# A change to a kernel

A Trainium2 kernel in raw Bass. Each change is traced through the code before it is run; then its result is given, and at the end why.

## The inputs

From the reference program:

~~~python
D_MODEL = 1024
BATCH = 1
SEQ = 256
DEPTH = 2
DEC_BATCH = 8
DEC_SEQ = 4
PAST_LEN = 256
PAGE_SIZE = 128
NSA_HEADS = 8
NSA_KV_HEADS = 2
NSA_GROUP = NSA_HEADS // NSA_KV_HEADS
HEAD_DIM = 64
NSA_WIDTH = NSA_HEADS * HEAD_DIM
KV_WIDTH = NSA_KV_HEADS * HEAD_DIM
CMP_BLOCK = 32
CMP_STRIDE = 16
CMP_HIDDEN = 128
SEL_BLOCK = 64
SEL_TOP_N = 16
SEL_FORCE = 1e4
WINDOW = 512
WIN_Q_BLOCK = 128
SEL_Q_BLOCK = 64
REL_BUCKETS = 32
REL_MAX_DIST = 128
M_HEADS = 4
M_HEAD_DIM = 128
M_WIDTH = M_HEADS * M_HEAD_DIM
CONV_W = 4
M_CHUNK = 64
D_FF = 2816
N_EXPERTS = 8
TOP_K = 2
MOE_BLOCK = 128
EPS = 1e-6
IN_WIDTHS = (NSA_WIDTH, KV_WIDTH, KV_WIDTH, KV_WIDTH, KV_WIDTH, KV_WIDTH, KV_WIDTH, 3 * NSA_HEADS, M_WIDTH, M_WIDTH, 2 * M_HEADS, D_MODEL, D_MODEL)
IN_COLS = NSA_WIDTH + 6 * KV_WIDTH + 3 * NSA_HEADS + 2 * M_WIDTH + 2 * M_HEADS + 2 * D_MODEL
kernel_name = 'nsa_mlstm_gated_hybrid_step'
~~~

The reference program's inputs, by name, type and shape:

~~~text
x_prompt: float32 [1, 256, 1024]
x_sample: float32 [8, 4, 1024]
cache_cmp_kv: float32 [2, 20, 128, 2, 2, 64]
cache_slc_kv: float32 [2, 20, 128, 2, 2, 64]
cache_win_kv: float32 [2, 8, 256, 2, 2, 64]
state_mlstm_C: float32 [2, 8, 4, 128, 128]
state_mlstm_n: float32 [2, 8, 4, 128]
state_mlstm_m: float32 [2, 8, 4]
state_mlstm_conv: float32 [2, 8, 3, 512]
page_table: int32 [8, 2]
rel_bias_table: float32 [32, 8]
norm_mix: float32 [2, 1024]
norm_ffn: float32 [2, 1024]
norm_final: float32 [1024]
w_in: float32 [2, 1024, 4384]
cmp_pe: float32 [2, 2, 32, 64]
cmp_w1: float32 [2, 2, 32, 64, 128]
cmp_w2: float32 [2, 2, 128, 64]
m_conv_w: float32 [2, 4, 512]
m_conv_b: float32 [2, 512]
m_qkv: float32 [2, 3, 4, 128, 128]
m_gate_bias: float32 [2, 2, 4]
m_norm: float32 [2, 512]
w_up_a: float32 [2, 512, 1024]
w_up_b: float32 [2, 512, 1024]
w_out: float32 [2, 1024, 1024]
ffn_w1: float32 [1, 1024, 2816]
ffn_w3: float32 [1, 1024, 2816]
ffn_w2: float32 [1, 2816, 1024]
moe_router: float32 [1, 1024, 8]
moe_w1: float32 [1, 8, 1024, 2816]
moe_w3: float32 [1, 8, 1024, 2816]
moe_w2: float32 [1, 8, 2816, 1024]
~~~

## The kernel

This version passes the check below. Parts that the changes do not touch are left out, as marked.

~~~python
from contextlib import ExitStack
import numpy as np
import concourse.bass as bass
from concourse import mybir
ALU = mybir.AluOpType
ACT = mybir.ActivationFunctionType
F32 = mybir.dt.float32
I32 = mybir.dt.int32
F32R = mybir.dt.float32r
AX = mybir.AxisListType
P = 128
D = 1024
KD = D // P
# ... lines 14 to 16 left out
N = T + NS
# ... lines 18 to 47 left out
def constants():
# ... lines 49 to 59 left out
    put("ones", np.ones((P, P)))
# ... lines 61 to 65 left out
    start = np.ones(N)
# ... lines 67 to 71 left out
    put("cvalid", np.stack([r >= 31, np.ones(P)], axis=1))
# ... lines 73 to 79 left out
    put("valid", np.stack([np.ones(P), np.ones(P), r < NS], axis=1))
# ... lines 81 to 121 left out
    def __init__(self, sem, per, first=0, n=None):
        self.sem, self.per, self.first, self.n = sem, per, first, per if n is None else n
    def at(self, l, k=None):
        return l * self.per + self.first + (self.n if k is None else k)
# ... lines 126 to 128 left out
def build(nc, a, outs):
    with ExitStack() as ctx:
# ... lines 131 to 140 left out
        def take(n, at=None):
# ... lines 142 to 153 left out
        hT = take(KD * N).rearrange("p (k n) -> p k n", k=KD)
# ... lines 155 to 182 left out
        xsq = take(KD * N, X_at + 2316).rearrange("p (k n) -> p k n", k=KD)
# ... lines 184 to 249 left out
        at = [RAW_AT]
# ... lines 251 to 264 left out
        at = [RAW_AT]
# ... lines 266 to 274 left out
        yg = [t.rearrange("p k n -> p (k n)")[:, 0:2 * D].rearrange("p (r c) -> p r c", r=2) for t in (hT, xT, hT)]
# ... lines 276 to 287 left out
        sq_out = [t.rearrange("p k n -> p (k n)")[:, 0:D] for t in (hT, xT)]
# ... lines 289 to 298 left out
        destf, gate2 = (rtake(6).rearrange("p (m r) -> p m r", m=3) for _ in range(2))
        nbB = rtake(P)
        gmx, gsum, fss, frs, rsd = (rtake(3) for _ in range(5))
        fsq = rtake(6).rearrange("p (m i) -> p m i", m=3)
        rel, gother = rtake(6), rtake(6)
        nbase, warm = rtake(1), rtake(1)
        Gl, Gr = (xin[:, i * 3 * P:(i + 1) * 3 * P].rearrange("p (m s) -> p m s", m=3) for i in range(2))
        GlT = rtake(N)
        cnt, nblk, estart, eend, nb2 = (rtake(1) for _ in range(5))
        ge1, ge2, Mw, off = (rtake(NITEM) for _ in range(4))
        desti = nc.alloc_sbuf_tensor_at("slots", [P, 6], I32, offset=BASE + 4 * TOT + 128)
        cvec = small[:, 0:2]
        nm = small[:, 2:6].rearrange("p (i r) -> p i r", i=2)
        sums = small[:, 6:10].rearrange("p (i r) -> p i r", i=2)
        gg = small[:, 10:14].rearrange("p (i r) -> p i r", i=2)
        cmx = small[:, 14:22]
        csm = small[:, 22:30]
        m0c = small[:, 30:38]
        snm = small[:, 38:41]
        ssm = small[:, 41:44]
        sgg = small[:, 44:47]
        dn = small[:, 48:51]
        dn2 = small[:, 52:55]
        dn3 = small[:, 56:59]
        mout = small[:, 60:69]
        warm_m = small[:, 69:70]
        gns = take(72).rearrange("p (m c) -> p m c", m=3)
        router = take(KD * NE).rearrange("p (k e) -> p k e", k=KD)
        ps = ctx.enter_context(nc.psum_tensor("ps", [P, 8, 512], F32))
        scr = nc.dram_tensor("bias_scratch", (H, WB), F32)
        gscr = nc.dram_tensor("gate_scratch", (2, NS, 24), F32)
        scr, gscr = scr.ap(), gscr.ap()
        xd = nc.dram_tensor("token_slots", (NITEM * P, D), F32).ap()
        def ev(name, per=1):
            return Event(ctx.enter_context(nc.semaphore(name)), per)
        wl = [ev(f"weights_in_{s}", 10) for s in range(3)]
        s_setup, w8_st, hank = ev("setup_in", 16 * 14).steps(80, 16, 128)
        s_xin = ev("x_in")
        y_st = ev("y_st", 16 * 3)
        pt_in, st_cmp = ev("pages_in"), ev("st_cmp", 16)
# ... lines 339 to 345 stand in the diff
        xg_ev, q_ev, kv_ev, u_ev, cst_ev, uc_d, if_ev, qz_ev = ev("mixer_vector", 26).steps(8, 4, 6, 4, 1, 1, 1, 1)
        cv_ev, gs_ev, o_ev, uc_a, ct_a, kt_ev, lf_a, lf_a2, row_a, hid_ev, kc_a = ev("mixer_scalar", 19).steps(
            1, 1, 4, 1, 5, 1, 1, 1, 1, 2, 1)
        lf_d, ct_d, lf_d2, row_d, c_ev, mqk_ev, hidr_ev, kc_d = ev("compress_vector", 19).steps(1, 4, 1, 1, 2, 8, 1, 1)
        cs_pe, cx_d, cx_a, cx_n, cx_t, pct_ev = (ev("cs_pe", 2), ev("cx_sub", 2), ev("cx_exp", 2), ev("cx_norm", 2),
                                                 ev("cx_tr", 2), ev("pct_ev", 2))
        s_pe, sa_ev, nm_ev, ex_ev, p_ev, t_pe, pt_ev, pv_pe, on_ev = (
            ev("scores_pe", 16), ev("scores_taken", 16), ev("rowmax", 16), ev("probs", 16), ev("probs_gated", 16),
            ev("probsT_pe", 16), ev("probsT_ev", 16), ev("pv_pe", 16), ev("on_ev", 2))
        sw_in = ev("past_in", 28 * 16)
        skt_pe, skt_a, skt_d = ev("skt_pe", 8), ev("skt_evA", 4), ev("skt_evD", 4)
        ss_pe, sadd, snm_ev, sex_ev, sps_ev, st_pe, spt_ev, spv_pe, son_ev = (
            ev("s_scores_pe", 2), ev("s_taken", 2), ev("s_max", 2), ev("s_probs", 2), ev("s_gated", 2),
            ev("s_probsT", 2), ev("s_probsT_ev", 2), ev("s_pv_pe", 2), ev("s_on_ev", 2))
        gsS_st, gsS_in = ev("sample_gates", 32).steps(16, 16)
        m0_in, c0_in, n0_in = ev("m0_in", 16), ev("c0_in", 16), ev("n0_in", 16)
        rt_pe, vt_pe = ev("mlstm_in_tensor", 7).steps(1, 6)
        rt_ev, wcb_ev, vt_ev = ev("mlstm_in_scalar", 5).steps(1, 1, 3)
        ktk_ev = ev("ktok_ev", 3)
        mz_ev = ev("mqz_ev")
        mb_pe, md_ev, me_ev, ma_ev, num_pe, mh_ev = (ev("mb_pe", 4), ev("md_ev", 4), ev("me_ev", 4), ev("ma_ev", 4),
                                                    ev("num_pe", 4), ev("mh_ev", 4))
        cp_pe, om_pe, no_pe = ev("mlstm_out_tensor", 6).steps(1, 4, 1)
        var2_ev, hn_ev, om_ev = ev("mlstm_out_vector", 9).steps(1, 4, 4)
        cp_ev, ms_ev, sd2_ev, no_ev = ev("mlstm_out_scalar", 4).steps(1, 1, 1, 1)
        cn_pe, cn_ev = ev("state_tensor", 4), ev("state_vector", 4)
        vz_ev, cs_ev = ev("vz_ev", 4), ev("c0_scaled", 4)
        gt_pe, gt_ev = ev("channel_gate_pe", 16), ev("channel_gate_ev", 16)
        fa_pe, f_pe, wo_pe = ev("merge_tensor", 24).steps(8, 8, 8)
        fa_ev, f_ev, wo_ev = ev("merge_vector", 24).steps(8, 8, 8)
        st_kv, st_state = ev("st_kv", 16 * 12), ev("st_state", 16 * 8)
        st_win = ev("st_win", 16)
        ff_pe, ff_a, ff_sil, ff_m, ff_h, ff_g = (ev("ff_pe", 22), ev("ff_scaled", 22), ev("ff_silu", 22), ev("ff_mult", 22), ev("ff_high", 22),
                                           ev("ff_low", 22))
        f_in = [ev(f"ffn_in_{i}") for i in range(NFRAW)]
        f_hi, f_lo, hh_ev, hl_ev = ev("ffn_unit_high", 34), ev("ffn_unit_low", 34), ev("rows_high_ev", KD), ev("rows_low_ev", KD)
        fy_pe, fy_ev = ev("fy_pe", 16), ev("fy_ev", 8)
        def fy_at(d):
            return fy_pe.at(0, 4 * (d // 2) + 3 + d % 2)
        def ffn_used(u):
            if u < 22:
                return ff_pe.sem, ff_pe.at(0, 2 * (u // 2) + 2)
            d, part = (u - 22) // 3, (u - 22) % 3
            return fy_pe.sem, fy_pe.at(0, 4 * d + (1, 2, 4)[part])
# ... lines 390 to 412 left out
        ident, ones, rev = c("ident"), c("ones"), c("rev")
# ... lines 414 to 441 left out
        def _(sp):
# ... lines 443 to 464 left out
            def mixer_chunk(l, j):
# ... lines 466 to 469 left out
                if j in cols:
# ... lines 471 to 475 left out
                    elif j == 4:
# ... lines 477 to 481 left out
                elif j == 5:
                    put(s, split(pslot(s, 32, P), a["cmp_w1"][l].rearrange("v (j p) e -> p (v j) e", p=P), (0, 11, 22, 32)))
                elif j == 6:
# ... lines 485 to 487 left out
            def half_chunk(l, name):
# ... lines 489 to 497 left out
                elif kind == "G":
# ... lines 499 to 511 left out
            for l in range(2):
# ... lines 513 to 528 left out
                if l == 0:
# ... lines 530 to 532 left out
                    for u in range(34):
# ... lines 534 to 536 left out
                        elif u == 3:
                            sp.wait_ge(wo_pe.sem, wo_pe.at(0, 4))
                        elif u >= NFRAW:
# ... lines 540 to 544 left out
                        else:
                            (d, part) = ((u - 22) // 3, (u - 22) % 3)
                            f0, f1 = FPART[part], FPART[part + 1]
# ... lines 548 to 575 left out
                    unit(0, "A", 0, 3, 3)
                    sp.wait_ge(st_kv.sem, st_kv.at(1))
                    sp.wait_ge(st_state.sem, st_state.at(1))
                    wf = a["vecs"][V_FFN + 8:V_FFN + 9, :]
                    sp.dma_start(wffn, bass.AP(wf.tensor, wf.offset, [[0, P], [1, D]])).then_inc(wf_in.sem, 16)
                    sp.wait_ge(wo_pe.sem, wo_pe.at(1, 4))
                    unit(0, "A", 0, 2, 2)
                    sp.wait_ge(wo_pe.sem, wo_pe.at(1, 6))
                    unit(0, "A", 1, 0, 4)
                    sp.wait_ge(wo_pe.sem, wo_pe.at(1, 8))
                    unit(0, "A", 1, 1, 5)
                    gf = a["vecs"][V_FIN:V_FIN + 1, :]
                    sp.dma_start(gfin, bass.AP(gf.tensor, gf.offset, [[0, P], [1, D]])).then_inc(gf_in.sem, 16)
                    sp.wait_ge(items.sem, items.at(0))
                    n1 = sp.value_load(itemi[0:1, NITEM + 1:NITEM + 2], min_val=1, max_val=NITEM - 1)
                    with sp.Fori(0, n1) as w:
                        e0 = sp.value_load(itemi[0:1, bass.ds(w, 1)], min_val=0, max_val=NE - 1)
                        e1 = sp.value_load(itemi[0:1, bass.ds(w + 1, 1)], min_val=0, max_val=NE - 1)
                        for i in range(NB_U):
                            u = i + AHEAD
                            kind, ch, j = BODY[u % NB_U]
                            sp.wait_ge(used.sem, NB_U * w + u + 7)
                            sp.sem_inc(asked.sem, 1)
                            unit(e1 if (kind, ch) == ("A", 0) or u >= NB_U else e0, kind, ch, j, (LEAD + u) % NRAW)
                    e0 = sp.value_load(itemi[0:1, bass.ds(n1, 1)], min_val=0, max_val=NE - 1)
                    for u in range(AHEAD, len(LAST)):
                        kind, ch, j = LAST[u]
                        sp.wait_ge(used.sem, NB_U * n1 + u + 7)
                        sp.sem_inc(asked.sem, 1)
                        unit(e0, kind, ch, j, (LEAD + u) % NRAW)
            for m in range(2):
                sp.wait_ge(fo_d.sem, fo_d.at(0, m + 1))
                sp.dma_start(outs["y_p"][0, m * P:m * P + P, :], xo[:, m, :]).then_inc(y_st.sem, 16)
            sp.wait_ge(fo_d.sem, fo_d.at(0, 3))
            sp.dma_start(outs["y_s"].rearrange("b t c -> (b t) c"), xo[0:NS, 2, :]).then_inc(y_st.sem, 16)
            sp.wait_ge(y_st.sem, y_st.at(0))
        @block.tensor
        def _(pe):
            def mm(out, lhsT, rhs, start=True, stop=True):
                return nc.tensor.matmul(out, lhsT, rhs, start=start, stop=stop)
# ... lines 616 to 628 stand in the diff
            m.then_inc(w8_pe.sem, 1)
            tr(ps[:, 2, 0:P], vrow[:, 0:P])
            tr(ps[:, 2, P:P + 24], vrow[0:24, P:2 * P]).then_inc(vt_pe0.sem, 1)
            pe.wait_ge(w8_ev.sem, w8_ev.at(0))
            rs = c("rowsel").rearrange("p (t r) -> p t r", t=TS)
            for t in range(TS):
                mm(ps[:, 3, 0:PAST], rs[0:H, t, :], w8[0:H, 3 - t:3 - t + PAST], t == 0, t == TS - 1)
            for t in range(TS):
                new = w8[0:H, DIM0 - t:DIM0 - t + TS]
                new = bass.AP(new.tensor, new.offset, [new.ap[0], [0, NB], [1, TS]])
                mm(ps[:, 3, PAST:N], rs[0:H, t, :], new, t == 0, t == TS - 1)
            for t in range(TS):
                m = mm(ps[:, 3, N:N + NC_BLK], rs[0:H, t, :], w8[0:H, 34 - t:34 - t + 16 * 14 + 1:16], t == 0, t == TS - 1)
            m.then_inc(bp1_pe.sem, 1)
            pe.wait_ge(s_xin.sem, s_xin.at(0, 80))
            for k in range(KD):
                if k >= 4:
                    pe.wait_ge(xt_ev.sem, xt_ev.at(0, k - 3))
                b = 4 + k % 4
                for m in range(3):
                    i = tr(ps[:, b, m * P:m * P + ROWS[m]], xtok[0:ROWS[m], m, k * P:k * P + P])
                i.then_inc(xt_pe.sem, 1)
            pe.wait_ge(hank.sem, hank.at(0))
            pe.wait_ge(xt_ev.sem, xt_ev.at(0, 8))
            for i in range(4):
                m = mm(ps[:, 4 + i, :], rev, Lh[:, 2 * i:2 * i + 2, 0:T])
            m.then_inc(bp1_pe.sem, 1)
            pe.wait_ge(bp_ev.sem, bp_ev.at(0, 1))
            for q in range(hq):
                m = mm(ps[:, 3, 256 * q:256 * q + 120], rev, Lh[:, :, 159 - P * q:159 - P * q + 225:16])
            m.then_inc(bp1_pe.sem, 1)
            for l in range(2):
                if l == 0:
                    pe.wait_ge(bp_ev.sem, bp_ev.at(0))
                    pe.wait_ge(vt_ev0.sem, vt_ev0.at(0))
                else:
                    pe.wait_ge(fy_ev.sem, fy_ev.at(0))
# ... lines 666 to 677 stand in the diff
                    m = tr(ps[:, 7, h * 24:h * 24 + 24], cvp[0:24, h * P:h * P + P])
                m.then_inc(cv_pe.sem, 1)
                for f in range(2):
                    pe.wait_ge(wl[(1 + f) % 3].sem, mixer_in(l, 1 + f))
                    w = pslot(1 + f, KD, KV_HALF)
                    for m in range(3):
                        b = (4 + 3 * f + m) % 8
                        if b < 2:
                            pe.wait_ge(q_ev.sem, q_ev.at(l, b + 1))
                        elif b == 7:
                            pe.wait_ge(cv_ev.sem, cv_ev.at(l))
                        for k in range(KD):
                            if f == 0 and m == 0:
                                pe.wait_ge(h_ev.sem, h_ev.at(2 * l, k + 1))
                            i = mm(ps[0:ROWS[m], b, 0:KV_HALF], hT[:, k, m * P:m * P + ROWS[m]], w[:, k, :], k == 0, k == KD - 1)
                        i.then_inc(kv_pe.sem, 1)
                pe.wait_ge(wl[0].sem, mixer_in(l, 3))
                w = pslot(0, KD, 512)
                for h in range(MH):
                    if h < 2:
                        pe.wait_ge(q_ev.sem, q_ev.at(l, 3 + h))
                    else:
                        pe.wait_ge(kv_ev.sem, kv_ev.at(l, h - 1))
                    for k in range(KD):
                        m = mm(ps[:, 2 + h, 0:N], w[:, k, h * P:h * P + P], hT[:, k, :], k == 0, k == KD - 1)
                    m.then_inc(u_pe.sem, 1)
                pe.wait_ge(wl[1].sem, mixer_in(l, 4))
                w = pslot(1, KD, 548)
                for h in range(MH):
                    pe.wait_ge(kv_ev.sem, kv_ev.at(l, 3 + h))
                    for k in range(KD):
                        m = mm(ps[:, (6 + h) % 8, 0:N], w[:, k, h * P:h * P + P], hT[:, k, :], k == 0, k == KD - 1)
                    m.then_inc(o_pe.sem, 1)
                pe.wait_ge(u_ev.sem, u_ev.at(l))
                for k in range(KD):
                    m = mm(ps[0:36, 2, 0:N], w[:, k, 512:548], hT[:, k, :], k == 0, k == KD - 1)
                m.then_inc(if_pe.sem, 1)
                pe.wait_ge(cmp_in.sem, cmp_in.at(l))
                for s in range(9):
                    if s >= 2:
# ... lines 718 to 763 left out
                def gate_tile(n, bank, part=None):
# ... lines 765 to 767 left out
                    if n >= 2 and part != 1:
                        pe.wait_ge(gt_ev.sem, gt_ev.at(l, n - 1))
                    for k in range(KD) if part is None else range(4 * part, 4 * part + 4):
                        m = mm(ps[:, bank, 0:N], w[:, k, (d % 2) * P:(d % 2) * P + P], hT[:, k, :], k == 0, k == KD - 1)
                    if part != 0:
# ... lines 773 to 854 left out
                def sample_values(t, bank, gate, gate_bank):
                    pe.wait_ge(spt_ev.sem, spt_ev.at(l, t + 1))
                    mm(ps[:, bank, 0:P], VcS[0:64, t, :], PTn[0:64, 2 * P:3 * P], True, False)
                    for b in range(4):
                        for r in range(2):
                            for g in range(2):
                                mm(ps[:, bank, 32 * b:32 * b + 32], swV[:, r, b, g, :], PTs[:, r, g, 32 * b:32 * b + 32],
                                   False, False)
                            gate_part(gate, gate_bank, 2 * b + r)
                    for r in range(2):
                        x = 384 + 256 * r
                        m = mm(ps[:, bank, 0:P], kv[0:NS, 2, x:x + P], PTn[0:NS, r * P:r * P + P], False, r == 1)
                    m.then_inc(spv_pe.sem, 1)
                def gate_part(n, bank, k):
# ... lines 869 to 873 left out
                    m = mm(ps[:, bank, 0:N], w[:, k, (d % 2) * P:(d % 2) * P + P], hT[:, k, :], k == 0, k == KD - 1)
# ... lines 875 to 931 left out
                def up_half(x, d, bank):
# ... lines 933 to 935 left out
                    for k in range(4):
                        m = mm(ps[:, bank, 0:N], w[:, 4 * x + k, (d % 2) * P:(d % 2) * P + P], src[:, k, :], k == 0, k == 3)
# ... lines 938 to 987 left out
                    if h == 3:
                        pe.wait_ge(fa_ev.sem, fa_ev.at(l, 7))
                    for m in range(3):
                        i = tr(ps[:, OM_BANK[h], m * P:m * P + ROWS[m]], hm[0:ROWS[m], m, h, :])
                    i.then_inc(om_pe.sem, 1)
                pe.wait_ge(fa_ev.sem, fa_ev.at(l))
                pe.wait_ge(om_ev.sem, om_ev.at(l))
                for d in range(8):
                    if d >= 2:
                        pe.wait_ge(f_ev.sem, f_ev.at(l, d - 1))
                    up_half(1, d, 5 - d % 2)
                    if d in (0, 2, 4):
                        state_update(1 + d // 2)
                    if d == 6:
                        pe.wait_ge(cn_ev.sem, cn_ev.at(l))
                        tr(ps[0:NS, 3, 0:P], C0[:, :, :, 128:129].rearrange("p b h e -> p (b h e)"))
                        tr(ps[0:MH, 3, P:2 * P], Cp[:, :, 128:129].rearrange("p h e -> p (h e)"))
                        for h in range(MH):
                            m = tr(ps[0:27, 6, h * P:h * P + P], cstage[:, h, :])
                        m.then_inc(no_pe.sem, 1)
                pe.wait_ge(f_ev.sem, f_ev.at(l))
                pe.wait_ge(no_ev.sem, no_ev.at(l))
                def by_tokens(k):
                    pe.wait_ge(wo_ev.sem, wo_ev.at(1, k + 1))
                    for m in range(3):
                        n = ROWS[m]
                        i = tr(ps[0:n, 2 + 2 * m + k // 4, (k % 4) * P:(k % 4) * P + P], xT[:, k, m * P:m * P + n])
                    if k % 4 == 3:
                        i.then_inc(xt2_pe.sem, 1)
                    i = mm(ps[64:72, 6, 0:N], router[:, k, :], xT[:, k, :], k == 0, k == KD - 1)
                    if k == KD - 1:
                        i.then_inc(lgt_pe.sem, 1)
                for d in range(8):
                    sem, at, w = in_of(f"W{d // 2}", l)
                    pe.wait_ge(sem, at)
                    if d >= 4 and l == 0:
                        pe.wait_ge(wo_ev.sem, wo_ev.at(l, d - 3))
                    if d >= 2 and l == 1:
                        pe.wait_ge(wo_ev.sem, wo_ev.at(l, d - 1))
                    b = d % 4 if l == 0 else d % 2
# ... lines 1028 to 1036 stand in the diff
                        mm(o, wh, xh, first, False)
                        mm(o, wh, xl, False, False)
                        return mm(o, wlo, xh, False, last)
                    for f in range(22):
                        b = 1 + 2 * (f % 3)
                        if f >= 3:
                            pe.wait_ge(ff_m.sem, ff_m.at(0, f - 2))
                        for x in range(2):
                            u = f - f % 2 + x
                            wh, wlo = (t.rearrange("p (k x) -> p k x", k=KD)[:, :, (f % 2) * P:(f % 2) * P + P]
                                       for t in (fhi[u % NFHI], flow[u % NFRAW]))
                            if f % 2 == 0:
                                pe.wait_ge(f_lo.sem, f_lo.at(0, u + 1))
                            if f < 2:
                                pe.wait_ge(wo_ev.sem, wo_ev.at(0, 6 + x if f == 0 else 8))
                            for k in range(KD):
                                if f == 0 and x == 0:
                                    pe.wait_ge(hl_ev.sem, hl_ev.at(0, k + 1))
# ... lines 1055 to 1061 stand in the diff
                            pe.wait_ge(fy_ev.sem, fy_ev.at(0, d - 2))
                        for part in range(3):
                            u = 22 + 3 * (d // 2) + part
                            f0, f1 = FPART[part], FPART[part + 1]
                            pe.wait_ge(f_lo.sem, f_lo.at(0, u + 1))
                            if d == 0:
                                pe.wait_ge(ff_g.sem, ff_g.at(0, f1))
                            for i in range(2):
                                wh, wlo = (t[:, 0:256 * (f1 - f0)].rearrange("p (f x) -> p f x", x=256)[:, :, i * P:i * P + P]
                                           for t in (fhi[u % NFHI], flow[u % NFRAW]))
                                for f in range(f0, f1):
                                    m = triple(ps[:, YBANK[(d + i) % 4], 0:N], wh[:, f - f0, :], wlo[:, f - f0, :],
# ... lines 1074 to 1081 stand in the diff
                    pe.sem_inc(used.sem, 8)
                    pe.wait_ge(lgt_d.sem, lgt_d.at(0))
                    for m in range(3):
                        i = nc.tensor.transpose(ps[0:ROWS[m], 0, 320 + 8 * m:328 + 8 * m], srow[64:72, m * P:m * P + ROWS[m]],
                                                ident[64:72, 64:72])
                    i.then_inc(lg_pe.sem, 1)
                    pe.wait_ge(xt2_ev.sem, xt2_ev.at(0))
                    pe.wait_ge(sel_d.sem, sel_d.at(0))
                    for m in range(3):
                        n = ROWS[m]
                        for j in range(m):
                            mm(ps[0:n, 6, 64 + 8 * m:72 + 8 * m], ones[:, 0:n], sel[:, j, :], j == 0, False)
                        mm(ps[0:n, 6, 64 + 8 * m:72 + 8 * m], c("tri")[0:n, 0:n], sel[0:n, m, :], m == 0, True)
                    for m in range(3):
                        i = mm(ps[0:NE, 6, 96:97], sel[0:ROWS[m], m, :], ones[0:ROWS[m], 0:1], m == 0, m == 2)
                    i.then_inc(pos_pe.sem, 1)
                    pe.wait_ge(x0_d.sem, x0_d.at(0))
                    for k in range(KD):
                        for m in range(3):
                            n = ROWS[m]
                            i = mm(ps[:, 4 + k // 4, (k % 4) * P:(k % 4) * P + P], h2[0:n, m, k * P:k * P + P], Sel0[0:n, m, :],
                                   m == 0, m == 2)
                    i.then_inc(x_pe.sem, 1)
                    pe.wait_ge(pos_d.sem, pos_d.at(0))
                    mm(ps[0:NE, 6, 100:101], c("etri")[0:NE, :], nblk[0:NE, :])
                    for m in range(3):
                        mm(ps[0:ROWS[m], 6, 104 + 8 * m:112 + 8 * m], nbB[0:NE, 0:ROWS[m]], c("etri")[0:NE, :])
                    mm(ps[:, 6, 148:149], nbB[0:NE, :], ones[0:NE, 0:1]).then_inc(nb_pe.sem, 1)
                    def turn_item():
                        for k in range(KD):
                            i = tr(ps[:, 4 + k // 4, (k % 4) * P:(k % 4) * P + P], xin[:, k * P:k * P + P])
                        i.then_inc(x_pe.sem, 1)
                    def product(o, xh, xl, wh, wlo, first, last):
                        mm(o, xh, wh, first, False)
                        mm(o, xh, wlo, False, False)
                        return mm(o, xl, wh, False, last)
                    def up(c, j, g):
                        n = 2 * CHW[c]
                        wh, wlo = (t[:, 0:2 * n].rearrange("p (k n) -> p k n", k=2) for t in (Wh[g % 3], Wl[g % NRAW]))
                        for i in range(2):
# ... lines 1122 to 1141 left out
                    def item(w, units):
                        turn_gated(w, 0)
                        for u, (kind, c, j) in enumerate(units):
# ... lines 1145 to 1148 left out
                            elif (kind, c, j) == ("C", 2, 0):
# ... lines 1150 to 1164 left out
                    for j in range(LEAD):
                        pe.wait_ge(lo.sem, j + 1)
                        up(0, j, j)
                        if j == 0:
                            pe.wait_ge(nb_d.sem, nb_d.at(0))
                            mm(ps[0:1, 6, 128:128 + NITEM], c("eidx")[0:NE, :], Mw[0:NE, :])
                            mm(ps[0:1, 6, 128 + NITEM:129 + NITEM], nblk[0:NE, :], ones[0:NE, 0:1]).then_inc(it_pe.sem, 1)
# ... lines 1172 to 1185 left out
        def _(act):
# ... lines 1187 to 1190 left out
            def norm(idx, done=None, k0=0):
                if done is None:
                    act.wait_ge(xt_ev.sem, xt_ev.at(0, 8))
                for k in range(k0, KD):
                    if done is not None:
                        act.wait_ge(done.sem, done.at(idx // 2 if idx % 2 else 0, k + 1))
                    fn(hT[:, k, :], xT[:, k, :], ACT.Square).then_inc(sq_ev.sem, 1)
                act.wait_ge(var_ev.sem, var_ev.at(idx))
                fn(srow, srow, ACT.Sqrt).then_inc(sd_ev.sem, 1)
                act.wait_ge(cv_pe.sem, cv_pe.at(idx // 2))
                copy(uext[:, :, T + 3:UE].rearrange("p h (b x) -> p h b x", b=NB)[:, :, :, 0:3],
                     ps[:, 7, 0:96].rearrange("p (h b x) -> p h b x", h=MH, b=NB)).then_inc(cv_ev.sem, 1)
# ... lines 1203 to 1207 left out
            for l in range(2):
                if l == 0:
                    fn(warm_m, c("eps"), ACT.Sqrt)
                norm(2 * l, fy_ev if l == 1 else None, 6 * l)
# ... lines 1212 to 1245 left out
                def gate_tanh(n, bank):
                    x, d = GATE_TILES[n]
                    act.wait_ge(gt_pe.sem, gt_pe.at(l, n + 1))
                    fn(gsig[d // 4][:, x, d % 4, :], ps[:, bank, 0:N], ACT.Tanh, scale=0.5).then_inc(gt_ev.sem, 1)
# ... lines 1250 to 1348 left out
                if l == 0:
# ... lines 1350 to 1358 left out
                    for k in range(KD):
                        act.wait_ge(h_ev.sem, h_ev.at(1, k + 1))
                        copy(hTh[k], hT[:, k, :]).then_inc(hh_ev.sem, 1)
                        act.wait_ge(wo_ev.sem, wo_ev.at(0, k + 1))
                        fn(xsq[:, k, :], xT[:, k, :], ACT.Square).then_inc(sq_ev.sem, 1)
# ... lines 1364 to 1367 left out
                    act.wait_ge(var_ev.sem, var_ev.at(1))
                    fn(srow, srow, ACT.Sqrt).then_inc(sd_ev.sem, 1)
# ... lines 1370 to 1381 left out
                    for u in range(26, 34):
# ... lines 1383 to 1385 left out
                        if u in (28, 31, 33):
                            for k in (2 * ((u - 26) // 3), 2 * ((u - 26) // 3) + 1):
                                act.wait_ge(fy_ev.sem, fy_ev.at(0, k + 1))
                                fn(hT[:, k, :], xT[:, k, :], ACT.Square).then_inc(sq_ev.sem, 1)
                else:
# ... lines 1391 to 1464 left out
                    def square_rows(i):
                        for m in range(3):
                            n = ROWS[m]
                            e = fn(hT.rearrange("p k n -> p (k n)")[0:n, 512 * m:512 * m + 512], ps[0:n, 2 + 2 * m + i, :],
# ... lines 1469 to 1485 left out
                    act.wait_ge(fsum_d.sem, fsum_d.at(0))
                    fn(rsd, rsd, ACT.Sqrt, scale=1.0 / D, bias=c("eps")).then_inc(rsd_a.sem, 1)
                    act.wait_ge(lgx_d.sem, lgx_d.at(0))
                    fn(gx[:, :, :], gx[:, :, :], ACT.Exp).then_inc(lgx_a.sem, 1)
                    item_high(0)
                    high_first(3)
                    act.wait_ge(items.sem, items.at(0))
                    n1 = act.value_load(itemi[0:1, NITEM + 1:NITEM + 2], min_val=1, max_val=NITEM - 1)
                    for u in range(2):
                        b = (LEAD + u) % NRAW
                        act.wait_ge(raw_in[b].sem, landed(BODY, u))
                        act.wait_ge(used.sem, u + 10)
                        copy(Wh[(LEAD + u) % 3], raw[b]).then_inc(hi.sem, 1)
                    act.wait_ge(used.sem, 12)
                    fn(sl[:, 0:CHW[0]], ab_ps[:, 0:CHW[0]], ACT.Silu).then_inc(m_sil.sem, 1)
                    act.wait_ge(raw_in[0].sem, landed(BODY, 2))
                    act.wait_ge(used.sem, 12)
                    copy(Wh[0], raw[0]).then_inc(hi.sem, 1)
                    with act.Fori(0, n1) as w:
                        item(w, BODY)
                    item(n1, LAST)
            def final_std(m):
                n = ROWS[m]
                act.wait_ge(fa_d.sem, fa_d.at(0, m + 1))
                fn(fss[0:n, m:m + 1], fss[0:n, m:m + 1], ACT.Sqrt, scale=1.0 / D, bias=c("eps")[0:n, :]).then_inc(fr_a.sem, 1)
            for m in range(3):
                n = ROWS[m]
                for i in range(2):
                    act.wait_ge(fx_d.sem, fx_d.at(0, 2 * m + i + 1))
                    fn(sq_out[m % 2][0:n, 512 * i:512 * i + 512], x2[0:n, m, 512 * i:512 * i + 512], ACT.Square,
                       accum_out=fsq[0:n, m, i:i + 1]).then_inc(fs_a.sem, 1)
                if m >= 1:
                    final_std(m - 1)
            final_std(2)
        @block.vector
        def _(dve):
            V = nc.vector
            def tt(out, x, y, op):
                return V.tensor_tensor(out, x, y, op)
            def bc(x, n):
# ... lines 1526 to 1532 stand in the diff
                V.reciprocal(srow, srow)
                dve.drain()
                for k in range(KD):
                    V.scalar_tensor_tensor(out=hT[:, k, :], in0=xT[:, k, :], scalar=vT[:, col + k:col + k + 1],
                                               in1=srow, op0=ALU.mult, op1=ALU.mult).then_inc(h_ev.sem, 1)
            dve.wait_ge(w8_pe.sem, w8_pe.at(0))
            for i in range(2):
                m = tt(w8[0:H, 272 * i:272 * i + 272], ps[0:H, i, 0:272], c("future")[0:H, 272 * i:272 * i + 272], ALU.add)
            m.then_inc(w8_ev.sem, 1)
            V.memset(ssum[:, :, :], 1.0)
            V.memset(R, 0.0)
            V.memset(Qz[:, :, :], 0.0)
            dve.wait_ge(bp1_pe.sem, bp1_pe.at(0))
            own = c("own").rearrange("p (m x) -> p m x", m=2)
            for t in range(2):
                V.tensor_copy(biasS[:, t, 0:PAST], ps[:, 3, 0:PAST])
                tt(biasS[:, t, PAST:N], ps[:, 3, PAST:N], own[:, t, :], ALU.add)
            V.tensor_copy(biasSc, ps[:, 3, N:N + NC_BLK]).then_inc(bp_ev.sem, 1)
            dve.wait_ge(bp2_pe.sem, bp2_pe.at(0))
            V.tensor_copy(biasP[:, :, :].rearrange("p (i h) x -> p i (h x)", i=4), ps[:, 4:8, :]).then_inc(bp_ev.sem, 1)
            dve.wait_ge(bp3_pe.sem, bp3_pe.at(0))
            for q in range(2):
                m = V.tensor_copy(biasC[:, q, :, :], ps[:, 3, 256 * q:256 * q + 120].rearrange("p (h n) -> p h n", h=H))
            m.then_inc(bp_ev.sem, 1)
            dve.wait_ge(s_xin.sem, s_xin.at(0, 80))
            dve.wait_ge(vt_ev0.sem, vt_ev0.at(0))
            tt(router[:, :, :], router[:, :, :], rep(vT[:, V_FFN + 8:V_FFN + 16], NE), ALU.mult)
            def rows_weighted(l, k):
                V.tensor_scalar(xg[:, k, :], xT[:, k, :], vT[:, V_MIX + 8 * l + k:V_MIX + 8 * l + k + 1], None, ALU.mult
                                ).then_inc(xg_ev.sem, 1)
            for l in range(2):
                dve.wait_ge(vt_ev0.sem, vt_ev0.at(0))
                if l == 0:
                    for k in range(KD):
                        dve.wait_ge(xt_ev.sem, xt_ev.at(0, k + 1))
                        rows_weighted(0, k)
                norm(2 * l, V_MIX + 8 * l)
                for g in range(G):
                    dve.wait_ge(q_pe.sem, q_pe.at(l, g + 1))
                    V.scalar_tensor_tensor(out=qT[:, g, :], in0=ps[:, g, 0:N], scalar=HD ** -0.5, in1=srow,
# ... lines 1573 to 1837 left out
                    tt(hm[0:NS, 2, h, :], hm[0:NS, 2, h, :], bc(ssi[0:NS, 2, h:h + 1], MD), ALU.mult).then_inc(hn_ev.sem, 1)
                gate_a(6)
                gate_a(7)
                dve.wait_ge(o_ev.sem, o_ev.at(l))
                for h in range(MH):
                    dve.wait_ge(om_pe.sem, om_pe.at(l, h + 1))
                    V.scalar_tensor_tensor(out=omT[:, h, :], in0=ps[:, OM_BANK[h], 0:N],
                                           scalar=vT[:, V_MN + 4 * l + h:V_MN + 4 * l + h + 1],
                                           in1=oT[:, h, :], op0=ALU.mult, op1=ALU.mult).then_inc(om_ev.sem, 1)
                state_added(0)
                for d in range(8):
                    dve.wait_ge(f_pe.sem, f_pe.at(l, d + 1))
                    x = gsig[d // 4][:, :, d % 4, :]
                    V.scalar_tensor_tensor(out=x[:, 1, :], in0=x[:, 1, :], scalar=1.0, in1=ps[:, 5 - d % 2, 0:N],
                                           op0=ALU.add, op1=ALU.mult)
                    dve.drain()
                    tt(merged[:, d, :], x[:, 0, :], x[:, 1, :], ALU.add).then_inc(f_ev.sem, 1)
                    if d in (0, 2, 4):
                        state_added(1 + d // 2)
                def lowest(g, n):
                    tt(Wl[g % NRAW][:, 0:n], raw[g % NRAW][:, 0:n], Wh[g % 3][:, 0:n].bitcast(F32), ALU.subtract
                       ).then_inc(lo.sem, 1)
                def unit_low(u):
                    dve.wait_ge(f_hi.sem, f_hi.at(0, u + 1))
                    n = FU if u < 22 else 256 * (FPART[(u - 22) % 3 + 1] - FPART[(u - 22) % 3])
                    tt(flow[u % NFRAW][:, 0:n], fraw[u % NFRAW][:, 0:n], fhi[u % NFHI][:, 0:n].bitcast(F32), ALU.subtract
                       ).then_inc(f_lo.sem, 1)
                def rows_low(k):
                    dve.wait_ge(hh_ev.sem, hh_ev.at(0, k + 1))
                    tt(hTl[k], hT[:, k, :], hTh[k].bitcast(F32), ALU.subtract).then_inc(hl_ev.sem, 1)
                if l == 0:
                    dve.wait_ge(st_kv.sem, st_kv.at(0))
                for d in range(8):
                    dve.wait_ge(wo_pe.sem, wo_pe.at(l, d + 1))
                    b = d % 4 if l == 0 else d % 2
                    V.scalar_tensor_tensor(out=xT[:, d, :], in0=ps[:, b, 0:N], scalar=0.5, in1=xT[:, d, :],
                                           op0=ALU.mult, op1=ALU.add).then_inc(wo_ev.sem, 1)
                    if l == 0:
                        dve.drain()
                        V.tensor_scalar(hT[:, d, :], xT[:, d, :], vT[:, V_FFN + d:V_FFN + d + 1], None, ALU.mult
# ... lines 1878 to 1883 stand in the diff
                        dve.wait_ge(hi.sem, d // 2 - 1)
                        lowest(d // 2 - 2, UW)
# ... lines 1886 to 1891 stand in the diff
                    V.reciprocal(srow, srow)
                    dve.wait_ge(st_state.sem, st_state.at(0))
                    dve.drain()
                    unit_low(2)
                    unit_low(3)
                    for f in range(24):
                        if 1 <= f < 23:
                            t = f - 1
                            b = 1 + 2 * (t % 3)
                            dve.wait_ge(ff_pe.sem, ff_pe.at(0, f))
                            if t >= 2:
                                dve.wait_ge(ff_m.sem, ff_m.at(0, t - 1))
                                dve.wait_ge(ff_g.sem, ff_g.at(0, t - 1))
                            tt(sil[:, t % 2, :], ps[:, b, 0:N], srow, ALU.mult).then_inc(ff_a.sem, 1)
                            tt(gf[:, t % 2, :], ps[:, b + 1, 0:N], srow, ALU.mult)
                            dve.wait_ge(ff_sil.sem, ff_sil.at(0, f))
                            dve.drain()
                            tt(gf[:, t % 2, :], gf[:, t % 2, :], sil[:, t % 2, :], ALU.mult).then_inc(ff_m.sem, 1)
                        if f >= 2:
                            dve.wait_ge(ff_h.sem, ff_h.at(0, f - 1))
                            tt(fgl[:, f - 2, :], gf[:, f % 2, :], fgh[:, f - 2, :].bitcast(F32), ALU.subtract).then_inc(ff_g.sem, 1)
                        if f % 2 == 0 and 2 <= f:
                            unit_low(f + 2)
                            unit_low(f + 3)
                    for u in range(26, 34):
                        unit_low(u)
                        if u in (27, 30, 33):
                            for d in (2 * ((u - 27) // 3), 2 * ((u - 27) // 3) + 1):
                                dve.wait_ge(fy_pe.sem, fy_at(d))
                                tt(xT[:, d, :], xT[:, d, :], ps[:, YBANK[d % 4], 0:N], ALU.add).then_inc(fy_ev.sem, 1)
                                dve.drain()
                                rows_weighted(1, d)
                    for d in (6, 7):
                        dve.wait_ge(fy_pe.sem, fy_at(d))
                        tt(xT[:, d, :], xT[:, d, :], ps[:, YBANK[d % 4], 0:N], ALU.add).then_inc(fy_ev.sem, 1)
                        dve.drain()
                        rows_weighted(1, d)
                else:
                    dve.wait_ge(st_state.sem, st_state.at(1))
                    dve.wait_ge(st_kv.sem, st_kv.at(1))
# ... lines 1932 to 1997 left out
                    V.tensor_scalar(nbB[0:NE, :], ones[0:NE, :], nblk[0:NE, :], None, ALU.mult).then_inc(pos_d.sem, 1)
# ... lines 1999 to 2341 left out
~~~

## The check

Each version is built for the chip and then run in the instruction-level simulator with its race detector on. The run must end, and the outputs must be finite and agree with the reference within bounds. A version can fail by a data race, a semaphore race, a deadlock, NaN or inf, wrong values, a read of memory that it has not written, or a refusal by the build. The simulator fills memory that was never written with NaN and refuses most reads of bytes that still belong to an earlier tile.

## Change 1, to the kernel above

~~~diff
--- before.py
+++ after.py
@@ -339,7 +339,7 @@
         w8_pe, vt_pe0, bp1_pe, xt_pe, bp2_pe, bp3_pe = ev("setup_tensor", 13).steps(1, 1, 1, 8, 1, 1)
         w8_ev, bp_ev = ev("setup_vector", 4).steps(1, 3)
         vt_ev0, xt_ev = ev("setup_scalar", 9).steps(1, 8)
-        sq_ev, ss_pe0, var_ev, sd_ev, h_ev = ev("sq_done", KD), ev("sumsq_pe"), ev("var_done"), ev("std_done"), ev("h_done", KD)
+        sq_ev, sqsum_ev, ss_pe0, var_ev, sd_ev, h_ev = ev("sq_done", KD), ev("sq_summed"), ev("sumsq_pe"), ev("var_done"), ev("std_done"), ev("h_done", KD)
         cvp_in, cmp_in = ev("conv_in", 16), ev("cmp_in", 16 * 34)
         q_pe, cv_pe, kv_pe, u_pe, o_pe, if_pe, ct_pe, kt_pe, hid_pe, mqk_pe, kc_pe = ev("mixer_tensor", 41).steps(
             4, 1, 6, 4, 4, 1, 9, 1, 2, 8, 1)
@@ -616,13 +616,10 @@
             def tr(out, x):
                 k = x.shape[0]
                 return nc.tensor.transpose(out, x, ident[0:k, 0:k])
-            def norm(idx, k0, k1):
+            def norm(idx):
                 bank, squares = (7, xsq) if idx == 1 else (4, hT)
-                for k in range(k0, k1):
-                    pe.wait_ge(sq_ev.sem, sq_ev.at(idx, k + 1))
-                    i = mm(ps[:, bank, 0:N], ones, squares[:, k, :], k == 0, k == KD - 1)
-                if k1 == KD:
-                    i.then_inc(ss_pe0.sem, 1)
+                pe.wait_ge(sqsum_ev.sem, sqsum_ev.at(idx))
+                mm(ps[:, bank, 0:N], ones, squares[:, 0, :]).then_inc(ss_pe0.sem, 1)
             pe.wait_ge(s_setup.sem, s_setup.at(0))
             for i in range(2):
                 m = mm(ps[0:H, i, 0:272], tab[0:NBUCKET, :], c("bucket")[0:NBUCKET, 272 * i:272 * i + 272])
@@ -666,12 +663,12 @@
                 pe.wait_ge(wl[0].sem, mixer_in(l, 0))
                 w = pslot(0, KD, 512)
                 for g in range(G):
-                    if g == 1:
-                        norm(2 * l, 0 if l == 0 else KD - 2, KD)
                     for k in range(KD):
                         if g == 0:
                             pe.wait_ge(xg_ev.sem, xg_ev.at(l, k + 1))
                         m = mm(ps[:, g, 0:N], w[:, k, g * P:g * P + P], xg[:, k, :], k == 0, k == KD - 1)
+                        if g == 1 and k == 3:
+                            norm(2 * l)
                     m.then_inc(q_pe.sem, 1)
                 pe.wait_ge(cvp_in.sem, cvp_in.at(l))
                 for h in range(MH):
@@ -1028,9 +1025,7 @@
                     for k in range(KD):
                         m = mm(ps[:, b, 0:N], w[:, k, (d % 2) * P:(d % 2) * P + P], merged[:, k, :], k == 0, k == KD - 1)
                     m.then_inc(wo_pe.sem, 1)
-                    if d >= 2 and l == 0:
-                        norm(1, d - 2, d - 1)
-                    elif d >= 2:
+                    if d >= 2:
                         by_tokens(d - 2)
                 if l == 0:
                     def triple(o, wh, wlo, xh, xl, first, last):
@@ -1055,7 +1050,7 @@
                                 m = triple(ps[:, b + x, 0:N], wh[:, k, :], wlo[:, k, :], hTh[k], hTl[k],
                                            k == 0, k == KD - 1)
                             if f == 0 and x == 0:
-                                norm(1, KD - 2, KD)
+                                norm(1)
                         m.then_inc(ff_pe.sem, 1)
                     for d in range(0, 8, 2):
                         if d >= 4:
@@ -1074,8 +1069,6 @@
                                                fgh[:, f, :], fgl[:, f, :], f == 0, f == 21)
                                 if i == 1 or part == 2:
                                     m.then_inc(fy_pe.sem, 1)
-                            if d >= 2 and part < 2:
-                                norm(2, d - 2 + part, d - 1 + part)
                 else:
                     by_tokens(KD - 2)
                     by_tokens(KD - 1)
@@ -1526,7 +1519,19 @@
                 return bass.AP(x.tensor, x.offset, list(x.ap[:-1]) + [[0, n]]) if x.ap[-1][1] == 1 else x
             def rep(x, n):
                 return bass.AP(x.tensor, x.offset, list(x.ap) + [[0, n]])
+            def squares_paired(idx, sq, k):
+                dve.wait_ge(sq_ev.sem, sq_ev.at(idx, k + 2))
+                tt(sq[:, k, :], sq[:, k, :], sq[:, k + 1, :], ALU.add)
+            def squares_summed(idx, sq):
+                dve.drain()
+                tt(sq[:, 0, :], sq[:, 0, :], sq[:, 2, :], ALU.add)
+                tt(sq[:, 4, :], sq[:, 4, :], sq[:, 6, :], ALU.add)
+                dve.drain()
+                tt(sq[:, 0, :], sq[:, 0, :], sq[:, 4, :], ALU.add).then_inc(sqsum_ev.sem, 1)
             def norm(idx, col):
+                for k in range(0, KD, 2):
+                    squares_paired(idx, hT, k)
+                squares_summed(idx, hT)
                 dve.wait_ge(ss_pe0.sem, ss_pe0.at(idx))
                 V.tensor_scalar(srow, ps[:, 4, 0:N], 1.0 / D, EPS, ALU.mult, ALU.add).then_inc(var_ev.sem, 1)
                 dve.wait_ge(sd_ev.sem, sd_ev.at(idx))
@@ -1878,6 +1883,8 @@
                                         ).then_inc(h_ev.sem, 1)
                         if d >= 1:
                             rows_low(d - 1)
+                        if d in (2, 4, 6):
+                            squares_paired(1, xsq, d - 2)
                         if d in (5, 6):
                             unit_low(d - 5)
                     if l == 1 and d in (4, 6):
@@ -1886,6 +1893,8 @@
                 dve.drain()
                 if l == 0:
                     rows_low(KD - 1)
+                    squares_paired(1, xsq, 6)
+                    squares_summed(1, xsq)
                     dve.wait_ge(ss_pe0.sem, ss_pe0.at(1))
                     V.tensor_scalar(srow, ps[:, 7, 0:N], 1.0 / D, EPS, ALU.mult, ALU.add).then_inc(var_ev.sem, 1)
                     dve.wait_ge(sd_ev.sem, sd_ev.at(1))
~~~

### Trace

1. The hunks in order.
 - Line 342: adds `sqsum_ev`, semaphore `"sq_summed"`, one step per norm.
 - PE `norm`: drops `k0, k1` and the per-k waits on `sq_ev`. One matmul of `squares[:, 0, :]` into bank 7 (idx 1) or bank 4 then increments `ss_pe0`.
 - PE q projection: `norm(2 * l)` moves from before g=1 to after g=1, k=3.
 - PE output projection: the two-armed `if d >= 2 and l == 0 / elif d >= 2` becomes one `if d >= 2: by_tokens(d - 2)`.
 - PE FFN: `norm(1, KD - 2, KD)` becomes `norm(1)`. The early `norm(2, ...)` calls in the fy loop go.
 - DVE: `squares_paired` and `squares_summed` are added and called in `norm`, in the l=0 residual loop and after it. They touch hT and xsq.

2. Semaphore values for the new event. `ev("sq_summed")` has per 1, so `at(0)`=1, `at(1)`=2, `at(2)`=3. DVE increments once in norm(0), once after the l=0 residual loop, once in norm(2). PE waits with idx 0, 1 and 2. The counts agree, and only DVE's final add increments it.

3. The sum tree. Pairs at k=0,2,4,6 put a+b in slots 0,2,4,6. After `dve.drain()`, slot 0 takes 0+2 and slot 4 takes 4+6. After a second drain, slot 0 takes 0+4. All eight squares are in slot 0. Is a read after write left open on the Vector queue? The Trainium skill's Vector engine page warns that the per-op pipeline flush does not make a same-engine read safe. Here explicit drains sit between dependent levels, and within a level the slots are disjoint. The last pair, `squares_paired(1, xsq, 6)`, is also followed by the drain that opens `squares_summed`. Closed.

4. Norm 0 on all engines. ACT writes `hT[:, k, :]` and increments `sq_ev`. DVE waits `sq_ev.at(0, k + 2)`, which is 2, 4, 6, 8, so both slots of each pair are written before it reads them. PE waits `sqsum_ev` >= 1 and then reads slot 0. DVE overwrites hT with h only after `ss_pe0.at(0)` and `sd_ev.at(0)`, so that read is over. The operands are two SBUF inputs from the same partitions, with the output in place. Legal and ordered.

5. Moving the norm inside g=1: does it break the accumulation? g=1 accumulates in bank 1 and the norm writes bank 4 with start true. By the skill's PSUM page a first matmul clears bits only in its own 2 KiB bank, so bank 1 keeps its bits for k=4..7. The name `m` still refers to the k=7 matmul when `m.then_inc(q_pe.sem, 1)` is attached.
 Bank 1 is now written before the squares are awaited. At l=0 its earlier reader is DVE's w8 add, which PE awaited with `w8_ev.at(0)`. At l=1 PE first waits `fy_ev.at(0)`, which follows DVE's FFN reads. Bank 4 at l=0 follows `bp_ev.at(0)` and the `xt_ev` wait. Closed.

6. Can PE and DVE wait on each other in norm 0? DVE needs `xt_ev`, which ACT provides, for `rows_weighted(0, k)`; then it needs `sq_ev`, whose ACT writes need only `xt_ev` 8. None of that needs q_pe, so PE's wait ends and DVE's later `q_pe` wait follows. No cycle.

7. The output projection at l=0. The loop is
 `for d in range(8): ... m.then_inc(wo_pe.sem, 1)`, then `if d >= 2: by_tokens(d - 2)`.
 The loop runs for both layers: it contains `if d >= 4 and l == 0` and `b = d % 4 if l == 0 else d % 2`. Formerly l=0 took the norm arm and only l=1 reached `by_tokens`. Does the new condition still exclude l=0? It tests d alone. At l=0, d=0 and d=1 do nothing extra; d=2 calls `by_tokens(0)`.

8. What `by_tokens(0)` does first: `pe.wait_ge(wo_ev.sem, wo_ev.at(1, k + 1))`, with layer index 1 written as a constant. `fa_ev, f_ev, wo_ev = ev("merge_vector", 24).steps(8, 8, 8)` share one semaphore with 24 steps per layer, and wo_ev comes third, so its first is 16. By `l * self.per + self.first + k` the target is 24 + 16 + 1 = 41.
 At that point layer 0 has given 8 for fa and 8 for f, and at most 3 for wo, since PE has issued d=0, 1, 2. The semaphore can stand at 19 at the highest.

9. Can DVE raise it to 41 while PE sits there? DVE's loop does `dve.wait_ge(wo_pe.sem, wo_pe.at(l, d + 1))`. With wo_pe third in its event, d=3 needs 16 + 4 = 20. PE has incremented for d=0, 1 and 2, giving 19. The increment for d=3 comes from PE after `by_tokens(0)` returns.
 DVE's other waits at d=0..2 end: `rows_low(d - 1)` needs `hh_ev`, and the pair at d=2 needs `sq_ev.at(1, 2)`=10, both from ACT's k=1 trip, which needs h_ev and wo_ev of d=1. So DVE finishes d=2 and stops at d=3 on PE, while PE stops on DVE's layer 1. No printed engine other than DVE increments wo_ev. The cycle is closed on every schedule.

10. The remaining places, briefly. The pairs at d=4 and d=6 and after the loop wait for `sq_ev` 12, 14 and 16, from ACT trips k=3, 5, 7; of DVE, each needs only work already issued. `norm(1)` in FFN writes bank 7 while f=0 uses banks 1 and 2. For idx 2, ACT's six early squares plus the two in its `norm(2, fy_ev, 6)` bring `sq_ev` to 24, and DVE waits up to 24. Early PE reads of hT are gone, and DVE's reads come before its own h writes. None of these is a fault, though `norm(1)` is never reached.

11. Weighing. The sum tree, the new semaphore and the moved norm are ordered. The collapsed condition sends layer 0 into `by_tokens`, whose wait for 41 cannot be met while DVE needs PE's fourth `wo_pe` increment. No earlier fault shows in the printed lines. The forecast is a deadlock at l=0, d=2 of the output projection.

Verdict before the run: it deadlocks (chance of passing: 3 in 100).

### Result

The version deadlocked.

~~~text
DeadlockException: Deadlock detected!
simulate(): machine quiescent with 55 timeline(s) still parked — deadlock:
  core 0 I-10199: parked on SemWait { wait: SyncWait { sync_type: semaphore, id: 195, ant_name: Some("fy_pe"), wait_mode: sem_ge_imm, wait_value: Some(16), wait_reg: None }, receive_overhead_ns: 8 }
  core 0 I-2061: parked on SemWait { wait: SyncWait { sync_type: semaphore, id: 175, ant_name: Some("merge_vector"), wait_mode: sem_ge_imm, wait_value: Some(41), wait_reg: None }, receive_overhead_ns: 29 }
  core 0 I-220: parked on SemWait { wait: SyncWait { sync_type: semaphore, id: 174, ant_name: Some("merge_tensor"), wait_mode: sem_ge_imm, wait_value: Some(20), wait_reg: None }, receive_overhead_ns: 0 }
[cut]
~~~

## Trying a fix

Steps 7 to 9 found this fault. I-2061's `merge_vector` 41 is the tensor queue's wait inside `by_tokens(0)`, and I-220's `merge_tensor` 20 is the vector queue's wait for the fourth `wo_pe`. The `by_tokens` call must again be confined to layer 1.

~~~diff
--- before.py
+++ after.py
@@ -1026,5 +1026,5 @@
                         m = mm(ps[:, b, 0:N], w[:, k, (d % 2) * P:(d % 2) * P + P], merged[:, k, :], k == 0, k == KD - 1)
                     m.then_inc(wo_pe.sem, 1)
-                    if d >= 2:
+                    if d >= 2 and l == 1:
                         by_tokens(d - 2)
                 if l == 0:
~~~

Layer 0 now issues all eight projections without entering `by_tokens`, and layer 1 keeps its calls. The code behind the deadlock now runs: `norm(1)` waits for `sq_summed` 2, which needs `sq_done` 16 and no later tensor work, and the third norm waits for 3 after `sq_done` 24. Bank 7 and the in-place sums look ordered. Left-out users of `xsq` remain a small risk. Chance of passing: 91 in 100.

The patched version passed the check.

The pass confirms that the layer test was what was missing. It does not prove the sum tree or the moved norm alone, and the patched version was not run on a chip. The patch cures the fault, adds no wait and gives up nothing of the change. "I-220's `merge_tensor` 20 is the vector queue's wait" is too firm: SP's `sp.wait_ge(wo_pe.sem, wo_pe.at(0, 4))` at u == 3 has the same target.

## Why change 1 failed

A wait can end only if its semaphore reaches the target through increments none of which needs the waiting engine to get past that wait first. Before the change, the first arm's `l == 0` test kept layer 0 out of `by_tokens`, whose target belongs to layer 1. A chip would hang too: the code makes the wait unsatisfiable, and the Trainium skill's page on debugging hangs lists unsatisfiable semaphore waits as a cause.

The trace in hindsight. The forecast before the run was right, and steps 7 to 9 decided it; their 41, 19 and 20 recount correctly. Step 9's "No printed engine other than DVE increments wo_ev" holds in the printed lines.

The pass of the patched version bears out, in the simulator, the readings of steps 3 to 6 and 10 about the sum tree, the moved norm and the semaphore counts, since it keeps them together. Step 10 counts on ACT's six early squares and its `norm` called with `6 * l`, both printed.

To carry over. When a change deletes one arm of an `if`/`elif`, check whether the surviving arm relied on the deleted arm's test, and compute every semaphore target in the cases that now reach it, here the other layer.
